# A change to a kernel

A Trainium2 kernel in Tile. Each change is traced through the code before it is run; then its result is given, and at the end why.

## The inputs

From the reference program:

~~~python
D_MODEL = 1024
BATCH = 1
SEQ = 512
DEPTH = 2
DEC_BATCH = 1
DEC_SEQ = 32
PAST_LEN = 512
CHUNK = 64
D_CONV = 1024
CONV_W = 3
N_HEADS = 16
QK_NOPE = 64
QK_ROPE = 32
V_HEAD = 64
Q_LORA = 384
KV_LORA = 256
D_FF = 2816
ROPE_THETA = 10000.0
EPS = 1e-6
Q_BLOCK = 128
ATTN_SCALE = (QK_NOPE + QK_ROPE) ** -0.5
NEG_INF = -1e30
D_IN = 3 * D_CONV + Q_LORA + KV_LORA + QK_ROPE + 2 * D_MODEL
kernel_name = "hybrid_shortconv_mla_stream_step"
_drawn_inputs = setup_inputs
def setup_inputs(seed: int = 0) -> dict:
    key = jax.random.key(seed)
    ks = jax.random.split(key, 24)
    f32 = jnp.float32
    def nrm(k, shape, scale):
        return jax.random.normal(k, shape, f32) * scale
    def gain(k, n):
        return 1.0 + 0.05 * jax.random.normal(k, (DEPTH, n), f32)
    return {
        "x_prompt": nrm(ks[0], (BATCH, SEQ, D_MODEL), 1.0),
        "x_sample": nrm(ks[1], (DEC_BATCH, DEC_SEQ, D_MODEL), 1.0),
        "state_conv": nrm(ks[2], (DEPTH, DEC_BATCH, CONV_W - 1, D_CONV), 1.0),
        "cache_ckv": nrm(ks[3], (DEPTH, DEC_BATCH, PAST_LEN, KV_LORA), 1.0),
        "cache_krope": nrm(ks[4], (DEPTH, DEC_BATCH, PAST_LEN, QK_ROPE), 1.0),
        "w_in": nrm(ks[5], (DEPTH, D_MODEL, D_IN), D_MODEL ** -0.5),
        "norm_attn_pre": gain(ks[6], D_MODEL),
        "norm_attn_post": gain(ks[7], D_MODEL),
        "norm_q": gain(ks[8], Q_LORA),
        "norm_kv": gain(ks[9], KV_LORA),
        "w_uq": nrm(ks[10], (DEPTH, Q_LORA, N_HEADS * (QK_NOPE + QK_ROPE)), Q_LORA ** -0.5),
        "w_ukv": nrm(ks[11], (DEPTH, KV_LORA, N_HEADS * (QK_NOPE + V_HEAD)), KV_LORA ** -0.5),
        "conv_w": nrm(ks[12], (DEPTH, CONV_W, D_CONV), CONV_W ** -0.5),
        "w_conv_out": nrm(ks[13], (DEPTH, D_CONV, D_MODEL), D_CONV ** -0.5),
        "w_attn_out": nrm(ks[14], (DEPTH, N_HEADS * V_HEAD, D_MODEL), (N_HEADS * V_HEAD) ** -0.5),
        "w_merge": nrm(ks[15], (DEPTH, D_MODEL, D_MODEL), D_MODEL ** -0.5),
        "norm_ffn_pre": gain(ks[16], D_MODEL),
        "norm_ffn_post": gain(ks[17], D_MODEL),
        "w_gate_up": nrm(ks[18], (DEPTH, D_MODEL, 2 * D_FF), D_MODEL ** -0.5),
        "w_down": nrm(ks[19], (DEPTH, D_FF, D_MODEL), D_FF ** -0.5),
    }
def setup_inputs(seed=0):
    import zlib
    import numpy as np
    out = dict(_drawn_inputs(seed))
    spreads = {}
    factors = {'norm_q': 7.212}
    for name, (base, spread) in spreads.items():
        noise = np.random.default_rng([zlib.crc32(name.encode()), seed]).standard_normal(out[name].shape)
        drawn = base * np.exp(spread * noise) if base else spread * noise
        out[name] = __import__('jax').numpy.asarray(drawn.astype(out[name].dtype))
    for name, factor in factors.items():
        out[name] = (out[name] * factor).astype(out[name].dtype)
    return out
~~~

## The kernel

This version passes the check below. Parts that the changes do not touch are left out, as marked.

~~~python
from contextlib import ExitStack
import concourse.bass as bass
import concourse.tile as tile
from concourse import mybir
from concourse._compat import with_exitstack
F32 = mybir.dt.float32
F32R = mybir.dt.float32r
I32 = mybir.dt.int32
AF = mybir.ActivationFunctionType
ALU = mybir.AluOpType
AX = mybir.AxisListType
P = 128
NL = 2
T = 544
TH = 272
NP = 512
NS = 32
PB = NP - TH
NC = 8
FFC = 22
EPS = 1e-6
QSCALE2 = 96.0
GO = {"attn_pre": 0, "attn_post": 8, "ffn_pre": 16, "ffn_post": 24, "q": 32, "kv": 35, "conv": 37}
NG = 61
VEC = {mybir.EngineType.DVE, mybir.EngineType.Activation}
TB3 = (0, 128, 144)
SHUF = [(i + 16) % 32 for i in range(32)]
# ... lines 28 to 52 left out
):
    nc = tc.nc
    pe, dve, act, pool = nc.tensor, nc.vector, nc.scalar, nc.gpsimd
    const = ctx.enter_context(tc.tile_pool(name="const", bufs=1))
    rawp = ctx.enter_context(tc.tile_pool(name="rawp", bufs=1))
    wp = ctx.enter_context(tc.tile_pool(name="wp", bufs=1))
    bp = ctx.enter_context(tc.tile_pool(name="bp", bufs=17))
    tp = ctx.enter_context(tc.tile_pool(name="tp", bufs=6))
    sp = ctx.enter_context(tc.tile_pool(name="sp", bufs=6))
    psp = ctx.enter_context(tc.tile_pool(name="psp", bufs=1, space=bass.MemoryType.PSUM))
    dramp = ctx.enter_context(tc.tile_pool(name="dramp", bufs=1, space=bass.MemoryType.DRAM))
    uid = [0]
    def nm(s):
        uid[0] += 1
        return f"{s}_{uid[0]}"
    def blk(shape, dt=F32, s="b"):
        return bp.tile(shape, dt, tag="b", name=nm(s))
    def tmp(shape, dt=F32, s="t"):
        return tp.tile(shape, dt, tag="t", name=nm(s))
    def small(shape, dt=F32, s="s"):
        return sp.tile(shape, dt, tag="s", name=nm(s))
    def tiny(shape, s="y"):
        return sp.tile(shape, F32, tag="y", name=nm(s), bufs=16)
    wide = [False]
    turn = [0]
    cnt = {}
    def ring(key, n):
        cnt[key] = cnt.get(key, -1) + 1
        return f"{key}{cnt[key] % n}"
    def bank(tag):
        t = ring(tag, {"d": 3, "s": 2, "t": 2, "v": 1}[tag])
        return psp.tile([P, 512], F32, tag=t, name=nm("ps_" + t))
    def psd(n=512):
        tag = "d"
        if wide[0]:
            tag = "dstdstd"[turn[0] % 7]
            turn[0] += 1
        return bank(tag)[:, :n]
    def f32(ap):
        return ap.bitcast(F32)
    ident = const.tile([P, P], F32, name="ident")
    ones = const.tile([P, P], F32, name="ones")
    cosT = const.tile([P, T], F32, name="cosT")
    sinT = const.tile([P, T], F32, name="sinT")
    gn = const.tile([P, NL, NG], F32, name="gn")
    histt = const.tile([P, NL, NC, 2], F32, name="histt")
# ... lines 99 to 101 left out
    x_mid = [dramp.tile([2, P, NC, TH], F32, name=f"x_mid{l}") for l in range(NL)]
    x_end = dramp.tile([2, P, NC, TH], F32, name="x_end")
    def g(l, key, c):
        return gn[:, l, GO[key] + c : GO[key] + c + 1]
    def split(hi, lo, src, eng_hi=None):
        act.copy(hi, src)
        dve.tensor_sub(lo, src, f32(hi))
    def raw_tile(spare=False):
        return blk([P, 1024], F32, "raw") if spare else rawp.tile([P, 1024], F32, tag=ring("raw", 2), name=nm("raw"))
    def w_tile(big):
        return blk([P, 2, 1024], F32R, "w") if big else wp.tile([P, 2, 1024], F32R, tag=ring("w", 3), name=nm("w"))
    def prep(src, width, big=False, spare=False):
        raw, w = raw_tile(spare), w_tile(big)
        nc.sync.dma_start(raw[:, :width], src)
        split(w[:, 0, :width], w[:, 1, :width], raw[:, :width])
        return w
    pre = {}
    def fetch(key, *args):
        if key not in pre:
            pre[key] = prep(*args)
    def take(key, *args):
        return pre.pop(key) if key in pre else prep(*args)
    feed, loaded, free, now = [], [], [0], [0]
    def load_next():
        key, src, width, gate = feed.pop(0)
        raw = raw_tile()
        nc.sync.dma_start(raw[:, :width], src)
        loaded.append((key, raw, width, gate, now[0]))
    def split_next():
        key, raw, width, gate, _ = loaded.pop(0)
        w = w_tile(gate is not None)
        split(w[:, 0, :width], w[:, 1, :width], raw[:, :width])
        pre[key] = w
        if gate is None:
            free[0] -= 1
    def tick():
        now[0] += 1
        if loaded and loaded[0][4] <= now[0] - 2 and (loaded[0][3]() if loaded[0][3] is not None else free[0] > 0):
            split_next()
        if feed and len(loaded) < 2:
            load_next()
    def claim(key):
        while key not in pre:
            if not loaded:
                load_next()
            split_next()
        return pre.pop(key)
    def mm3(ps, whi, wlo, xhi, xlo, first, last):
        pe.matmul(ps, lhsT=wlo, rhs=xhi, start=first, stop=False)
        pe.matmul(ps, lhsT=whi, rhs=xlo, start=False, stop=False)
        pe.matmul(ps, lhsT=whi, rhs=xhi, start=False, stop=last)
    def dense(ps, w, rhs, nk, off=0, k0=0, first=True, last=True):
        for k in range(nk):
            o = off + k * P
            mm3(ps, w[:, 0, o : o + P], w[:, 1, o : o + P], rhs[0][:, k0 + k, :], rhs[1][:, k0 + k, :],
                first and k == 0, last and k == nk - 1)
            if chains and (k % 4 == 3 or k == nk - 1):
                step()
    chains = []
    def step():
        with tc.high_priority(offset=100):
            for ch in list(chains):
                if next(ch, 0) == 0:
                    chains.remove(ch)
    def drain():
        while chains:
            step()
    class Acc:
        def __init__(self):
            self.t = None
            self.q = []
        def square(self, src):
            sq = small([P, TH], s="sq")
            act.activation(sq, src, AF.Square)
            self.q.append(sq)
        def merge(self):
            sq = self.q.pop(0)
            if self.t is None:
                self.t = sq
            else:
                n = small([P, TH], s="acc")
                dve.tensor_add(n, self.t, sq)
                self.t = n
        def add(self, src):
            self.square(src)
            self.merge()
    def rsqrt_cols(accs):
        n = 3 * len(accs)
        ps = psd(n)
# ... lines 191 to 208 left out
    def bcast(y, tag="v"):
        ps = bank(tag)[:, :TH]
        for b, o in enumerate(TB3):
            pe.transpose(ps[:, o : o + P], y[:, b : b + 1].to_broadcast([P, P]), ident)
        return ps
    FS = 1.0 / (NC * P)
    def stages(n, *fs):
        for t in range(n + len(fs) - 1):
            for d, f in enumerate(fs):
                if 0 <= t - d < n:
                    f(t - d)
    NW = NC // 2
    def pair(t, c):
        return t[:, 2 * c : 2 * c + 2, :]
    def wide_r(r):
        return r.unsqueeze(1).to_broadcast([P, 2, TH])
    class Acc2:
        def __init__(self):
            self.q = []
            self.w = None
            self.t = None
        def square(self, src):
            sq = tmp([P, 2, TH], s="sqw")
            act.activation(sq, src, AF.Square)
            self.q.append(sq)
        def merge(self):
            sq = self.q.pop(0)
            if self.w is None:
                self.w = sq
            else:
                dve.tensor_add(self.w, self.w, sq)
        def fold(self):
            self.t = small([P, TH], s="acc")
            dve.tensor_add(self.t, self.w[:, 0, :], self.w[:, 1, :])
    def norm_split(l, key, src, r):
        hi = blk([P, NC, TH], F32R, "hh")
        lo = blk([P, NC, TH], F32R, "hl")
        t = {}
        def scale(c):
            t[c] = tmp([P, 2, TH], s="hf")
            dve.tensor_mul(t[c], pair(src, c), wide_r(r))
            for e in range(2):
                act.mul(hi[:, 2 * c + e, :], t[c][:, e, :], g(l, key, 2 * c + e))
        def low(c):
            for e in range(2):
                cc = 2 * c + e
                dve.scalar_tensor_tensor(lo[:, cc, :], t[c][:, e, :], g(l, key, cc), f32(hi[:, cc, :]),
                                         op0=ALU.mult, op1=ALU.subtract)
        stages(NW, scale, low)
        return hi, lo
    def post_chain(pre_l, pre_key, m, acc, xb, x_dst, gaps, hf, full=None, raw=None, scales=None, keep=None):
        def pause(i):
            for _ in range(gaps[i]):
                yield
# ... lines 263 to 270 left out
        def scale(c):
            dve.tensor_mul(pair(m, c), pair(m, c), wide_r(r))
        def resid(c):
            dve.tensor_add(pair(xb, c), pair(m, c), pair(xb, c))
            (nc.scalar if pre_key is None else nc.gpsimd).dma_start(pair(x_dst, c), pair(xb, c))
            if pre_key is None:
                return
            if raw is not None:
                for k in (2 * c, 2 * c + 1):
                    act.mul(hi[:, k, :], xb[:, k, :], g(pre_l, pre_key, k))
            else:
                acc2.square(pair(xb, c))
        def low(c):
            for k in (2 * c, 2 * c + 1):
                dve.scalar_tensor_tensor(lo[:, k, :], xb[:, k, :], g(pre_l, pre_key, k), f32(hi[:, k, :]),
                                         op0=ALU.mult, op1=ALU.subtract)
            acc2.square(pair(xb, c))
# ... lines 288 to 312 left out
    class P1Src:
        def __init__(self, a, b):
            self.s = a, b
        def __contains__(self, hf):
            return hf in self.s[hf]
        def __getitem__(self, hf):
            return self.s[hf][hf]
    def first_chain(hf, raw, rr, full):
        xb = blk([P, NC, TH], F32, "x0")
        hi = blk([P, NC, TH], F32R, "gh")
        lo = blk([P, NC, TH], F32R, "gl")
        raw[hf] = hi, lo
        acc = Acc2()
        def load(q):
            nc.sync.dma_start(pair(xb, q), pair(x0[hf], q))
        def scale(q):
            for c in (2 * q, 2 * q + 1):
                act.mul(hi[:, c, :], xb[:, c, :], g(0, "attn_pre", c))
                dve.scalar_tensor_tensor(lo[:, c, :], xb[:, c, :], g(0, "attn_pre", c), f32(hi[:, c, :]),
                                         op0=ALU.mult, op1=ALU.subtract)
# ... lines 333 to 346 left out
    def rope_apply(xr):
        sh = tmp([P, T], s="sh")
        dve.stream_shuffle(sh, xr, SHUF)
        dve.tensor_mul(sh, sh, sinT)
        dve.tensor_mul(xr, xr, cosT)
        dve.tensor_add(xr, xr, sh)
# ... lines 353 to 357 left out
        raw, w = raw_tile(True), w_tile(False)
# ... lines 359 to 372 left out
    H = (0, 2, 3, 4, 6, 9, 10, 12, 14)
    F = (3, 3, 0, 2, 0)
    GM = ((1, 3, 8, 9, 0, 0), (7, 2, 10, 6, 0, 0))
    GD = ((1, 3, 5, 3, 0, 0), (2, 3, 7, 4, 1, 4))
    for l in range(NL):
# ... lines 378 to 392 left out
        def gate_u(ue, cs, hf, ps):
            if hf == 0:
                dve.tensor_mul(ue[:, 2 : 2 + TH], cs[0], ps)
            else:
                dve.tensor_mul(ue[:, 2 + TH : 2 + NP], cs[1][:, :PB], ps[:, :PB])
                dve.tensor_mul(ue[:, NP + 4 :], cs[1][:, PB:], ps[:, PB:])
# ... lines 399 to 424 left out
        def qk_norms(hf):
            qk[hf], qk[2 + hf] = rsqrt_cols([(acck[hf], 1.0 / 256, EPS), (accq[hf], QSCALE2 / 384, EPS * QSCALE2)])
        if l == 0:
            pend = []
            def evict(n):
                for _ in range(n):
                    p1_evict(*pend.pop(0))
# ... lines 432 to 447 left out
            def w3(m):
                if m == 5:
                    nc.sync.dma_start(cosT, rope[0])
                    nc.sync.dma_start(sinT, rope[1])
                fetch(("in", 0, m), w_in[0, m], 1024, True, m in (4, 5))
# ... lines 453 to 475 left out
        slot = [blk([P, 4, NP], F32R, f"slot{i}") for i in range(2)]
# ... lines 477 to 483 left out
        qsn = const.tile([P, 8, 64], F32, tag="qsn", name=nm("qsn"))
        pool.memset(qsn, 0.0)
        z = [blk([P, NC, TH], F32, "z") for _ in range(2)]
        ncv = const.tile([P, NC, 4], F32, name=f"ncv{l}")
        def conv_units():
            for i in range(NC):
# ... lines 490 to 504 left out
                L = NP + NS + 2
# ... lines 506 to 519 left out
        def gate_units():
            for hf in range(2):
                tg[hf] = blk([P, NC, TH], F32, "tg")
            for m in range(NC):
                wg = prep(w_in[l, 30 + m], 1024)
                for hf in range(2):
                    ps = psd(TH)
                    dense(ps, wg, h[hf], NC)
                    act.copy(tg[hf][:, m, :], ps)
                    yield
        def chain_units():
            yield from conv_units()
            yield from gate_units()
        du = chain_units()
        def fill(n=1):
            for _ in range(n):
                next(du, None)
# ... lines 537 to 540 left out
        for hf in range(2):
# ... lines 542 to 546 left out
        for hf in range(2):
# ... lines 548 to 562 left out
        cns = const.tile([NS, 2, 256], F32R, tag="cns", name=nm("cns"))
# ... lines 564 to 573 left out
        at = [blk([P, NC, TH], F32, "at") for _ in range(2)]
        TB = {(0, 1): (0, 0), (0, 0): (0, 256), (1, 0): (1, 0), (1, 1): (1, 256), (1, 2): (2, 256), (1, 3): (2, 0)}
        vs = {}
        def attn_group(r):
            wa = prep(w_a[l, r, :, 0:384], 384)
            xr = tmp([P, T], s="xr")
            for hf in range(2):
                ps = psd(TH)
                dense(ps, wa, qn[hf], 3)
                act.copy(xr[:, hf * TH : (hf + 1) * TH], ps)
            rope_apply(xr)
            split(rh, rl, xr[:, :NP])
            for i in range(4):
                s = slice(32 * i, 32 * i + 32)
                split(qbd[s, 0, r, s], qbd[s, 1, r, s], xr[s, NP:])
        def attn_v(r):
# ... lines 590 to 592 left out
            for t2 in range(2):
# ... lines 594 to 600 left out
                for t in range(2):
                    pr = ps[:, t * 256 : t * 256 + 256].rearrange("p (q e d) -> p q e d", q=2, e=2)
                    split(vq[:, 2 * t2 + t, :, 0::3, :], vq[:, 2 * t2 + t, :, 1:3, :], pr)
            vs[r] = v
        wbs = {}
        def prep_k(j):
            wb = wbs[j] = prep(w_b[l, j], 640)
            ps = psd(512)
            for k in range(2):
                o = 384 + k * P
                mm3(ps, wb[:, 0, o : o + P], wb[:, 1, o : o + P], c[:, 0, k, :NP], c[:, 1, k, :NP], k == 0, k == 1)
            for i in range(2):
                s = slice(64 * i, 64 * i + 64)
                split(slot[i][s, 2, :], slot[i][s, 3, :], ps[s, :])
                hq = 32 * ((2 * j + i) % 4)
                b0 = 64 if i == 0 else 0
                nc.gpsimd.dma_start(slot[i][b0 : b0 + 32, 0, :], rh[hq : hq + 32, :])
                nc.gpsimd.dma_start(slot[i][b0 : b0 + 32, 1, :], rl[hq : hq + 32, :])
        def prep_q(j):
            for hf in range(2):
                ps = psd(TH)
                dense(ps, wbs[j], qn[hf], 3)
                n = TH if hf == 0 else PB
                for i in range(2):
                    s = slice(64 * i, 64 * i + 64)
                    split(slot[i][s, 0, hf * TH : hf * TH + n], slot[i][s, 1, hf * TH : hf * TH + n], ps[s, :n])
                    if hf == 1:
                        act.copy(qsn[s, j, 32 * i : 32 * i + 32], ps[s, PB:])
        probs = {}
        last_exp = [None]
        def attn_s(k, qt):
            sl = slot[k % 2]
            n = (256, 256, 384, 512)[qt]
            nk = (qt + 1) * P
            ps = bank("s")
            q = slice(qt * P, qt * P + P)
            mm3(ps[:, :n], sl[:, 0, q], sl[:, 1, q], sl[:, 2, :n], sl[:, 3, :n], True, True)
            mx = tiny([P, 1])
            dve.tensor_reduce(mx, ps[:, :nk], axis=AX.X, op=ALU.max, negate=True)
            pr = tmp([P, NP], s="pr")
            sm = tiny([P, 1])
            act.activation(pr[:, :nk], ps[:, :nk], AF.Exp, bias=mx, accum_out=sm)
# ... lines 643 to 646 left out
        TP = (((1, 1, 1), (2, 0, 0), (3, 1, 0)),
              ((0, 2, 0), (1, 3, 0), (2, 2, 1), (3, 3, 1)),
              ((1, 3, 3), (2, 2, 2), (3, 3, 2)))
        def attn_t(b):
            pt = bank("t")
            for o, qt, kt in TP[b]:
                pe.transpose(pt[:, o * P : o * P + P], probs[qt][:, kt * P : kt * P + P], ident)
            o = 0 if b == 1 else P
            split(pth[:, b, o:], ptl[:, b, o:], pt[:, o:])
        def attn_pv(k):
            j, i = k // 2, k % 2
# ... lines 658 to 660 left out
            for qp in range(2):
                nkt = 2 + 2 * qp
                for kt in range(nkt):
# ... lines 664 to 667 left out
                    pe.matmul(out, lhsT=both, rhs=pth[:, b, o : o + 256], start=False, stop=kt == nkt - 1)
            s, low = slice(64 * i, 64 * i + 64), slice(64 - 64 * i, P - 64 * i)
            rest = tmp([P, NP], s="rest")
            act.copy(rest[s, :], pv[low, :])
            dve.tensor_add(at[0][s, j, :], pv[s, :TH], rest[s, :TH])
            dve.tensor_add(at[1][s, j, :PB], pv[s, TH:], rest[s, TH:])
# ... lines 674 to 680 left out
        for k in range(16):
            if k == 12:
                krc = tmp([P, NP], s="krc")
                nc.gpsimd.dma_start(krc, krope_t[l])
                split(krs[:, 0, :NP], krs[:, 1, :NP], krc)
            attn_s(k, 0)
            attn_s(k, 1)
# ... lines 688 to 690 left out
            attn_t(0)
            if k % 4 == 0 and k > 0:
                attn_v(k // 4)
            if k % 2 == 1 and k < 15:
                prep_k(k // 2 + 1)
            if k % 4 == 2 and k < 14:
                attn_group(k // 4 + 1)
            fill()
            attn_t(1)
            attn_t(2)
            if k % 2 == 1 and k < 15:
                prep_q(k // 2 + 1)
            if k in H:
                fill()
            attn_pv(k)
        nc.gpsimd.dma_start(conv_out[l], ncv)
        ct = blk([P, 2, 2, T], F32R, "ct")
        cn = blk([P, 2, 4, 256], F32R, "cn")
        for src, dst in ((ckv_t, ct[:, :, :, :NP]), (ckv_n, cn)):
            raw = rawp.tile([P, 1024], F32, tag=ring("raw", 2), name=nm("raw"))
            nc.sync.dma_start(raw, src[l])
            rr = raw.rearrange("p (a b) -> p a b", a=2 if src is ckv_t else 4)
            split(dst[:, 0], dst[:, 1], rr)
        act.copy(ct[:, :, :, NP:], f32(c[:, :, :, NP:]))
        qcs, prs, ptss = {}, {}, {}
        def smp_q(hh):
            uk = rawp.tile([P, 4, 256], F32, tag=ring("raw", 2), name=nm("uk"))
            nc.sync.dma_start(uk, w_ukt[l, hh])
            qc = blk([P, 2, 2, 256], F32R, "qc")
            for m in range(2):
                ps = psd(256)
                for j in range(4):
                    pe.matmul(ps[:, j * 64 : j * 64 + 64], lhsT=uk[:, j, m * P : m * P + P],
                              rhs=qsn[:, 4 * hh + j, :], start=True, stop=True)
                split(qc[:, 0, m, :], qc[:, 1, m, :], ps)
            qcs[hh] = qc
        def smp_s(hh, gi):
            qc = qcs[hh]
            gg = slice(gi * P, gi * P + P)
            pr = tmp([P, T], s="prs")
            mxs, pss, sms = [], [], []
            for n0 in (0, TH):
                ps = bank("s")[:, :TH]
                ns = slice(n0, n0 + TH)
                for k in range(2):
                    mm3(ps, qc[:, 0, k, gg], qc[:, 1, k, gg], ct[:, 0, k, ns], ct[:, 1, k, ns], k == 0, False)
                mm3(ps, qbd[:, 0, 2 * hh + gi], qbd[:, 1, 2 * hh + gi], krs[:, 0, ns], krs[:, 1, ns], False, True)
                mx = tiny([P, 1])
                dve.tensor_reduce(mx, ps, axis=AX.X, op=ALU.max, negate=True)
                mxs.append(mx)
                pss.append(ps)
            mx = tiny([P, 1])
            dve.tensor_tensor(mx, mxs[0], mxs[1], op=ALU.min)
            for i, n0 in enumerate((0, TH)):
                sm = tiny([P, 1])
                last_exp[0] = act.activation(pr[:, n0 : n0 + TH], pss[i], AF.Exp, bias=mx, accum_out=sm)
                sms.append(sm)
            sm = tiny([P, 1])
            dve.tensor_add(sm, sms[0], sms[1])
            rs = tiny([P, 1])
            dve.reciprocal(rs, sm)
            dve.tensor_scalar_mul(pr, pr, rs)
            prs[gi] = pr
        def smp_t(hh, gi):
            gg = slice(gi * P, gi * P + P)
            if gi == 0:
                ptss[hh] = (blk([P, 2, 4, 256], F32R, "pts"), tmp([NS, 2, 256], F32R, s="pte"))
            pts, pte = ptss[hh]
            pr = prs[gi]
            pt = bank("t")
            for kt in range(4):
                pe.transpose(pt[:, kt * P : kt * P + P], pr[:, kt * P : kt * P + P], ident)
            p4 = pt.rearrange("p (k n) -> p k n", k=4)
            split(pts[:, 0, :, gg], pts[:, 1, :, gg], p4)
            pt = bank("t")
            pe.transpose(pt[:NS, :P], pr[:, NP:], ident)
            split(pte[:, 0, gg], pte[:, 1, gg], pt[:NS, :P])
        cxs = {}
        def smp_c(hh):
            pts, pte = ptss[hh]
            cx = tmp([P, 2, 256], s="cx")
            for m in range(2):
                ps = psd(256)
                mo = slice(m * P, m * P + P)
                for kt in range(4):
                    mm3(ps, cn[:, 0, kt, mo], cn[:, 1, kt, mo], pts[:, 0, kt, :], pts[:, 1, kt, :], kt == 0, False)
                mm3(ps, cns[:, 0, mo], cns[:, 1, mo], pte[:, 0, :], pte[:, 1, :], False, True)
                act.copy(cx[:, m, :], ps)
            cxs[hh] = cx
        def smp_v(hh):
            uv = rawp.tile([P, 2, 512], F32, tag=ring("raw", 2), name=nm("uv"))
            nc.sync.dma_start(uv, w_uv[l, hh])
            ps = psd(256)
            for j in range(4):
                for m in range(2):
                    pe.matmul(ps[:, j * 64 : j * 64 + 64], lhsT=uv[:, m, j * P : j * P + P],
                              rhs=cxs[hh][:, m, j * 64 : j * 64 + 64], start=m == 0, stop=m == 1)
            p4 = ps.rearrange("p (j i q) -> p j i q", j=4, i=2)
            for i in range(2):
                s = slice(64 * i, 64 * i + 64)
                act.copy(at[1][s, 4 * hh : 4 * hh + 4, PB:], p4[s, :, i, :])
        def expand(src, dst):
            for hf in range(2):
                hi = blk([P, NC, TH], F32R, "xh")
                lo = blk([P, NC, TH], F32R, "xl")
                for q in range(4):
                    s = slice(2 * q, 2 * q + 2)
                    split(hi[:, s, :], lo[:, s, :], src[hf][:, s, :])
                dst.append((hi, lo))
        zz, aa = [], []
        smp_q(0)
# ... lines 802 to 826 left out
        with tc.issue_after(last_exp[0].ins):
            for hf in range(2):
                for q in range(4):
                    s = slice(2 * q, 2 * q + 2)
                    act.activation(tg[hf][:, s, :], tg[hf][:, s, :], AF.Sigmoid)
        for m in range(NC):
            wo = prep(w_mix[l, m], 1024)
            for hf in range(2):
                ps = psd(TH)
                dense(ps, wo, zz[hf], NC)
                dve.tensor_mul(tg[hf][:, m, :], tg[hf][:, m, :], ps)
        mxb = [(blk([P, NC, TH], F32R, "mh"), blk([P, NC, TH], F32R, "ml")) for _ in range(2)]
        for m in range(NC):
            wg = prep(w_in[l, 38 + m], 1024)
            sg = [None, None]
            for hf in range(2):
                ps = psd(TH)
                dense(ps, wg, h[hf], NC)
                sg[hf] = small([P, TH], s="sg")
                act.activation(sg[hf], ps, AF.Sigmoid)
            wo = prep(w_mix[l, 8 + m], 1024)
            for hf in range(2):
                ps = psd(TH)
                dense(ps, wo, aa[hf], NC)
                dve.tensor_mul(sg[hf], sg[hf], ps)
                dve.tensor_add(sg[hf], sg[hf], tg[hf][:, m, :])
                split(mxb[hf][0][:, m, :], mxb[hf][1][:, m, :], sg[hf])
        def tail(units, key, widths, rhs, l, post_key, pre_l, pre_key, x_src, x_dst, gaps, outs, before=None):
            mres = [blk([P, NC, TH], F32, "m") for _ in range(2)]
            accs = [Acc(), Acc()]
            ws = {}
            left = [NC, NC]
            for n, (m, hf) in enumerate(units):
                left[hf] -= 1
                ps = psd(TH)
                if before is not None:
                    before(m, hf)
                for pi, wdt in enumerate(widths):
                    if (m, pi) not in ws:
                        ws[(m, pi)] = claim((key, m, pi))
                    dense(ps, ws[(m, pi)], rhs(hf, pi), wdt // P, first=pi == 0, last=pi == len(widths) - 1)
                    if (m, 1 - hf) not in units[n + 1 :] or (m, hf) == (5, 0) and len(widths) > 1:
                        del ws[(m, pi)]
                        if key == "mg" and m < 3 or key == "dn" and m != 6:
                            free[0] += 1
                    if pi < len(widths) - 1:
                        tick()
                done.add((key, m, hf))
                if accs[hf].q:
                    accs[hf].merge()
                accs[hf].square(ps)
                act.mul(mres[hf][:, m, :], ps, g(l, post_key, m))
                if left[hf] == 0:
                    accs[hf].merge()
                if (key, m, hf) == ("mg", 0, 1):
                    act.activation(tiny([P, 1]), ones[:, 0:1], AF.Silu)
                tick()
                if left[hf] == 0:
                    xb = blk([P, NC, TH], F32, "xb")
                    for q in range(NW):
                        nc.gpsimd.dma_start(pair(xb, q), pair(x_src(hf), q))
                    chains.append(post_chain(pre_l, pre_key, mres[hf], accs[hf], xb, x_dst(hf), gaps[hf], hf, **outs[hf]))
        done = set()
        last = l == NL - 1
        GR, GN = 4, 6
        DW = (1024, 1024, 768)
        def after(*u):
            return lambda: u in done
        def w_g(j, gate):
            return ("gu", j), w_gu[l, j], 1024, gate
        def w_d(m, gate):
            return [(("dn", m, p), w_dn[l, m, :, 1024 * p : 1024 * p + DW[p]], DW[p], gate) for p in range(3)]
        feed += [(("mg", m, 0), w_mix[l, 16 + m], 1024, None if m < 3 else lambda: True) for m in range(8)]
        feed += [w_g(j, None) for j in range(3)] + [w_g(j, after("mg", j, 1)) for j in range(3, 2 * GR)]
        feed += [w_g(j, None) for j in range(2 * GR, 2 * GN)]
        xs = x0 if l == 0 else x_end
        r2 = tmp([P, 2, TH], s="r2")
        vec = tc.manual_schedule(engines=VEC)
        vec.__enter__()
        free[0] = 3
        load_next()
        for _ in range(3):
            load_next()
            split_next()
        load_next()
        now[0] += 1
        units = [(m, hf) for hf in range(2) for m in range(8)]
        h2, ready, keep = {}, set(), {}
        tail(units, "mg", (1024,), lambda hf, pi: mxb[hf], l, "attn_post", l, "ffn_pre",
                  lambda hf: xs[hf], lambda hf: x_mid[l][hf], GM,
                  [dict(raw=h2, scales=(r2, ready), keep=keep)] * 2)
        fx = [[blk([P, n, TH], F32, "fx") for n in (8, 8, 6)] for _ in range(2)]
        wg, held, sls = {}, [], {}
        def gate(i, hf, ps):
            sl = small([P, TH], s="sl")
            dve.tensor_mul(sl, ps, r2[:, hf, :])
            act.activation(sl, sl, AF.Silu)
            sls[(i, hf)] = sl
        def up(i, hf, ps):
            sl = sls[(i, hf)]
            dve.tensor_mul(sl, sl, r2[:, hf, :])
            dve.tensor_mul(fx[hf][i // 8][:, i % 8, :], sl, ps)
        xf = {}
        later = []
        def form(name, k, src):
            if name not in xf:
                xf[name] = blk([P, 2, 4, TH], F32R, "xf")
            hi, lo = xf[name][:, 0, k : k + 2, :], xf[name][:, 1, k : k + 2, :]
            act.copy(hi, src)
            while later:
                later.pop(0)()
            later.append(lambda: dve.tensor_sub(lo, src, f32(hi)))
        def x_forms():
            def quarter(hf, half, k):
                return keep[hf][:, 4 * half + k : 4 * half + k + 2, :]
            for hf in range(2):
                while hf not in ready:
                    yield False
                for half in range(2):
                    for k in (0, 2):
                        q = quarter(hf, half, k)
                        for e in range(2):
                            c = 4 * half + k + e
                            dve.scalar_tensor_tensor(q[:, e, :], q[:, e, :], g(l, "ffn_pre", c), r2[:, hf, :],
                                                     op0=ALU.mult, op1=ALU.mult)
                        if hf == 0 or half == 1:
                            form(("B11", "B21", "", "B22")[2 * hf + half], k, q)
                        yield True
            b11, b21, b12, b22 = [lambda k, hf=hf, half=half: quarter(hf, half, k) for hf in range(2) for half in range(2)]
            for name, o, x, y, op in (("T1", b11, b11, b12, ALU.subtract), ("T3", b12, b22, b12, ALU.subtract),
                                      ("T2", b22, b22, b11, ALU.add), ("T4", b21, b22, b21, ALU.subtract)):
                for k in (0, 2):
                    dve.tensor_tensor(o(k), x(k), y(k), op=op)
                    form(name, k, o(k))
                    yield True
            while later:
                later.pop(0)()
        NB = FFC - GN
        NQ = 7 * NB
        LEAD = 10
        wt, raws_ = {}, {}
        wlater = []
        def w_load(b, part):
            def src(u, half):
                return w_gu[l, 2 * (GN + b) + u, :, 512 * half : 512 * half + 512]
            if part == 0:
                gs = rawp.tile([P, 1024], F32, tag=ring("raw", 2), name=nm("raw"))
                s1 = tmp([P, 512], s="s1")
                g0, s3 = gs[:, 0:512], gs[:, 512:1024]
                nc.sync.dma_start(g0, src(0, 0))
                nc.sync.dma_start(s1, src(1, 0))
                nc.sync.dma_start(s3, src(1, 0))
                nc.gpsimd.dma_start(s1, src(1, 1), accum_op=ALU.add)
                nc.gpsimd.dma_start(s3, src(0, 0), accum_op=ALU.add)
                raws_[b] = {"g0": g0, "s1": s1, "s3": s3}
            else:
                for key, u in (("g1", 0), ("u1", 1)):
                    t = tmp([P, 512], s=key)
                    nc.sync.dma_start(t, src(u, 1))
                    raws_[b][key] = t
        def w_form(q):
            return [wt[q // 2][:, e, 512 * (q % 2) : 512 * (q % 2) + 512] for e in range(2)]
        def produce(q):
            if q >= NQ:
                return
            b, f = q // 7, q % 7
            rw = raws_[b]
            if f == 1:
                rw["s2"] = tmp([P, 512], s="s2")
                dve.tensor_add(rw["s2"], rw["s1"], rw["g0"])
            elif f == 5:
                dve.tensor_add(rw["s2"], rw["s2"], rw["g1"])
            src = rw[("g0", "s2", "s3", "s1", "g1", "s2", "u1")[f]]
            if q % 2 == 0:
                n = q // 2
                wt[n] = w_tile(n % 2 == 1 or n == 0 or 2 * n >= NQ - 3)
            hi, lo = w_form(q)
            act.copy(hi, src)
            while wlater:
                wlater.pop(0)()
            wlater.append(lambda: dve.tensor_sub(lo, src, f32(hi)))
            if q == NQ - 1:
                wlater.pop(0)()
            if f == 2 and b + 1 < NB:
                w_load(b + 1, 0)
            if f == 4 and b + 1 < NB:
                w_load(b + 1, 1)
        runs = [(i, hf) for hf in range(2) for i in range(GR)] + [(i, hf) for i in range(GR, GN) for hf in range(2)]
        xg = x_forms()
        xdone, xq = [False], [0]
        for n, (i, hf) in enumerate(runs):
            while hf not in h2:
                step()
            pss = []
            for u in range(2):
                if (i, u) not in wg:
                    wg[(i, u)] = claim(("gu", 2 * i + u))
                ps = psd(TH)
                dense(ps, wg[(i, u)], h2[hf], NC)
                if hf == 1 and not 3 <= 2 * i + u < 2 * GR:
                    free[0] += 1
                pss.append(ps)
                if hf in ready:
                    while held:
                        a = held.pop(0)
                        gate(a[0], a[1], a[2][0])
                        up(a[0], a[1], a[2][1])
                    if u == 0:
                        gate(i, hf, ps)
                    else:
                        if (i, hf) not in sls:
                            gate(i, hf, pss[0])
                        up(i, hf, ps)
                tick()
                d = 2 * n + u - 4 * GR
                if n >= GR - 1:
                    for _ in range(2):
                        if next(xg, None) is None:
                            break
                if d == 1:
                    w_load(0, 0)
                    w_load(0, 1)
                if 3 <= d:
                    for _ in range(2):
                        produce(xq[0])
                        xq[0] += 1
            if (i, hf) not in sls:
                held.append((i, hf, pss))
        for _ in xg:
            pass
        while chains:
            step()
        for m in (0, 1, 2, 3, 4, 5, 6, 7, 5):
            feed += w_d(m, None if m != 6 else after("dn", 3, 0))
        if not last:
            feed += [(("in", l + 1, m), w_in[l + 1, m], 1024, after("dn", 7, 0) if m < 8 else None) for m in range(10)]
        ff = [[(blk([P, n, TH], F32R, "fh"), blk([P, n, TH], F32R, "fl")) for n in (8, 8, 6)] for _ in range(2)]
        def f_split(hf, gi, k):
            s = slice(k, k + 2)
            split(ff[hf][gi][0][:, s, :], ff[hf][gi][1][:, s, :], fx[hf][gi][:, s, :])
        todo = [(hf, gi, k) for hf in range(2) for gi, n in enumerate((8, 8, 6)) for k in range(0, n, 2)]
        while xq[0] < LEAD:
            produce(xq[0])
            xq[0] += 1
        order = ("B11", "T2", "T3", "T1", "B21", "B22", "T4")
        for b in range(NB):
            i = GN + b
            f0, f1 = [fx[hf][i // 8][:, i % 8, :] for hf in range(2)]
            for f in range(7):
                q = 7 * b + f
                ps = psd(TH)
                hi, lo = w_form(q)
                x = xf[order[f]]
                for k in range(4):
                    s = slice(k * P, k * P + P)
                    mm3(ps, hi[:, s], lo[:, s], x[:, 0, k, :], x[:, 1, k, :], k == 0, k == 3)
                if f == 0:
                    u1 = small([P, TH], s="u1")
                    act.copy(u1, ps)
                elif f == 1:
                    u2 = small([P, TH], s="u2")
                    dve.tensor_sub(u2, u1, ps)
                elif f == 2:
                    u3 = small([P, TH], s="u3")
                    dve.tensor_add(u3, u2, ps)
                elif f == 3:
                    c22 = small([P, TH], s="c22")
                    dve.tensor_add(c22, u3, ps)
                    dve.tensor_add(u2, u2, ps)
                elif f == 4:
                    dve.tensor_add(u1, u1, ps)
                    act.activation(u1, u1, AF.Silu)
                elif f == 5:
                    dve.tensor_add(u2, u2, ps)
                    act.activation(u2, u2, AF.Silu)
                else:
                    dve.tensor_add(u3, u3, ps)
                    dve.scalar_tensor_tensor(f0, u3, -1.0, u1, op0=ALU.mult, op1=ALU.mult)
                    dve.scalar_tensor_tensor(f1, c22, -1.0, u2, op0=ALU.mult, op1=ALU.mult)
                produce(q + LEAD)
                e = q - NQ
                if e in (-9, -8, -6, -3):
                    load_next()
                if e in (-7, -4, -1):
                    split_next()
                if e in (-5, -3, -2):
                    f_split(*todo.pop(0))
        free[0] = 0
        def f_splits(m, hf):
            while todo and todo[0][0] == hf:
                f_split(*todo.pop(0))
        units = [(m, hf) for m in range(5) for hf in range(2)] + [(5, 0), (6, 0), (7, 0), (7, 1), (6, 1), (5, 1)]
        h, raws, sready = {}, {}, set()
        outs = [{}, {}]
        if not last:
            rr = tmp([P, 2, TH], s="rr")
            outs = [dict(full=h), dict(full=h, raw=raws, scales=(rr, sready))]
        tail(units, "dn", DW, lambda hf, pi: ff[hf][pi], l, "ffn_post", l + 1, None if last else "attn_pre",
             lambda hf: x_mid[l][hf], lambda hf: y_out[hf] if last else x_end[hf], GD, outs, f_splits)
        if last:
            drain()
            vec.__exit__(None, None, None)
def _layout(inputs):
    import numpy as np
    d = {k: np.asarray(v) for k, v in inputs.items()}
    def tiles(w, mt):
        k, n = w.shape
        return np.ascontiguousarray(w.reshape(k // P, P, n // mt, mt).transpose(2, 1, 0, 3)).reshape(n // mt, P, -1)
    def halves(x):
        return np.ascontiguousarray(x.reshape(2, TH, NC, P).transpose(0, 3, 2, 1))
    a = {}
    a["x0"] = halves(np.concatenate([d["x_prompt"][0], d["x_sample"][0]], axis=0))
    a["hist"] = np.ascontiguousarray(d["state_conv"][:, 0].reshape(NL, 2, NC, P).transpose(3, 0, 2, 1))
    gl = []
    for k in ("norm_attn_pre", "norm_attn_post", "norm_ffn_pre", "norm_ffn_post", "norm_q", "norm_kv"):
        gl.append(d[k].reshape(NL, -1, P).transpose(2, 0, 1))
    gl.append(d["conv_w"].reshape(NL, 3, NC, P).transpose(3, 0, 2, 1).reshape(P, NL, 24))
    a["gains"] = np.ascontiguousarray(np.concatenate(gl, axis=2))
    pos = np.arange(T, dtype=np.float32)
# ... lines 1146 to 1148 left out
    a["rope"] = np.stack([np.tile(np.concatenate([cos, cos]), (4, 1)), np.tile(np.concatenate([-sin, sin]), (4, 1))]).astype(np.float32)
# ... lines 1150 to 1159 left out
    a["krope_t"] = np.ascontiguousarray(np.tile(d["cache_krope"][:, 0].transpose(0, 2, 1), (1, 4, 1)))
    win, wa, wb, wmix, wgu, wdn, wukt, wuv = ([] for _ in range(8))
    for l in range(NL):
        w = d["w_in"][l]
        cols = [w[:, 3072:3712], np.tile(w[:, 3712:3744], (1, 4))]
        for i in range(NC):
            cols += [w[:, o + i * P : o + i * P + P] for o in (1024, 2048, 0)]
        cols += [w[:, 3744:4768], w[:, 4768:5792]]
        win.append(tiles(np.concatenate(cols, axis=1), P))
        uq = d["w_uq"][l].reshape(384, 16, 96)
        ukv = d["w_ukv"][l].reshape(256, 16, 128)
# ... lines 1171 to 1173 left out
        vv = np.ascontiguousarray(ukv[:, :, 64:]).reshape(256, 1024)
        wa.append(np.concatenate([qr, tiles(vv, 256)], axis=2))
        wb.append(np.concatenate([qnp, tiles(kn.reshape(256, 1024), P)], axis=2))
        wmix.append(np.concatenate([tiles(d[k][l], P) for k in ("w_conv_out", "w_attn_out", "w_merge")], axis=0))
        gu = tiles(d["w_gate_up"][l], P)
        wgu.append(np.stack([gu[:FFC], gu[FFC:]], axis=1).reshape(2 * FFC, P, 1024))
        wdn.append(tiles(d["w_down"][l], P))
        wukt.append(kn.reshape(256, 2, 4, P).transpose(1, 3, 2, 0).reshape(2, P, 4, 256))
        wuv.append(vv.reshape(2, P, 2, 512).transpose(2, 1, 0, 3))
    for k, v in (("w_in", win), ("w_a", wa), ("w_b", wb), ("w_mix", wmix), ("w_gu", wgu), ("w_dn", wdn), ("w_ukt", wukt), ("w_uv", wuv)):
        a[k] = np.ascontiguousarray(np.stack(v))
    return a
_OUTS = [("y_out", (2, P, NC, TH)), ("conv_out", (NL, P, NC, 4)), ("ckv_out", (NL, P, 2, T)), ("kr_out", (NL, 32, T))]
def kernel(**inputs):
# ... lines 1188 to 1193 left out
    for name, v in a.items():
        arrays[f"in_{name}"] = v
        args.append(nc.dram_tensor(f"in_{name}", v.shape, F32, kind="ExternalInput").ap())
    for name, shape in _OUTS:
        args.append(nc.dram_tensor(f"out_{name}", shape, F32, kind="ExternalOutput").ap())
    with tile.TileContext(nc, schedule_with_timeline_sim=True) as tc, tc.manual_schedule(engines={mybir.EngineType.SP, mybir.EngineType.Pool, mybir.EngineType.PE}):
        kernel_body(tc, *args)
    r = run_bass_kernel_spmd(nc, [arrays], core_ids=[0]).results[0]
# ... lines 1202 to 1205 left out
    def o(v):
        return np.ascontiguousarray(v)
# ... lines 1208 to 1210 left out
~~~

## The check

Each version is built for the chip and then run in the instruction-level simulator with its race detector on. The run must end, and the outputs must be finite and agree with the reference within bounds. A version can fail by a data race, a semaphore race, a deadlock, NaN or inf, wrong values, a read of memory that it has not written, or a refusal by the build. The simulator fills memory that was never written with NaN and refuses most reads of bytes that still belong to an earlier tile. Tile gives a tile its slot at its first write; tiles of one tag take their slots in the order in which the code first writes them, while other ready work may be reordered; a deadlock over slots is found when the kernel is built. The race detector takes semaphore waits and drains, with what follows from them, as order. Queue order serves between TensorE's matmuls and transposes, except in the row-tile case below; on another engine it does not order a compute instruction's write after an earlier compute instruction's read, whatever the distance. It also counts as data races, when nothing orders them, two engines on one PSUM bank and 32-partition quadrant, reads included; two matmuls from different row tiles of one tiling mode into one bank and quadrant; and two Pool instructions in which different Q7 cores both read or both write the same 16 partitions, the cores being counted from each operand's start partition. A wait on an engine's compute instruction covers its earlier compute instructions. Most reads of SBUF or PSUM bytes last written under another tensor's name are refused, padding included.

## Change 1, to the kernel above

~~~diff
--- before.py
+++ after.py
@@ -915,7 +915,7 @@
         tail(units, "mg", (1024,), lambda hf, pi: mxb[hf], l, "attn_post", l, "ffn_pre",
                   lambda hf: xs[hf], lambda hf: x_mid[l][hf], GM,
                   [dict(raw=h2, scales=(r2, ready), keep=keep)] * 2)
-        fx = [[blk([P, n, TH], F32, "fx") for n in (8, 8, 6)] for _ in range(2)]
+        fx = [blk([P, 4, 2, TH], F32, "fx") for _ in range((FFC + 3) // 4)]
         wg, held, sls = {}, [], {}
         def gate(i, hf, ps):
             sl = small([P, TH], s="sl")
@@ -925,7 +925,7 @@
         def up(i, hf, ps):
             sl = sls[(i, hf)]
             dve.tensor_mul(sl, sl, r2[:, hf, :])
-            dve.tensor_mul(fx[hf][i // 8][:, i % 8, :], sl, ps)
+            dve.tensor_mul(fx[i // 4][:, i % 4, hf, :], sl, ps)
         xf = {}
         later = []
         def form(name, k, src):
@@ -962,55 +962,43 @@
             while later:
                 later.pop(0)()
         NB = FFC - GN
-        NQ = 7 * NB
-        LEAD = 10
-        wt, raws_ = {}, {}
+        wt, rws = {}, {}
         wlater = []
-        def w_load(b, part):
+        def w_load(b):
             def src(u, half):
                 return w_gu[l, 2 * (GN + b) + u, :, 512 * half : 512 * half + 512]
-            if part == 0:
-                gs = rawp.tile([P, 1024], F32, tag=ring("raw", 2), name=nm("raw"))
-                s1 = tmp([P, 512], s="s1")
-                g0, s3 = gs[:, 0:512], gs[:, 512:1024]
-                nc.sync.dma_start(g0, src(0, 0))
-                nc.sync.dma_start(s1, src(1, 0))
-                nc.sync.dma_start(s3, src(1, 0))
-                nc.gpsimd.dma_start(s1, src(1, 1), accum_op=ALU.add)
-                nc.gpsimd.dma_start(s3, src(0, 0), accum_op=ALU.add)
-                raws_[b] = {"g0": g0, "s1": s1, "s3": s3}
-            else:
-                for key, u in (("g1", 0), ("u1", 1)):
-                    t = tmp([P, 512], s=key)
-                    nc.sync.dma_start(t, src(u, 1))
-                    raws_[b][key] = t
-        def w_form(q):
-            return [wt[q // 2][:, e, 512 * (q % 2) : 512 * (q % 2) + 512] for e in range(2)]
-        def produce(q):
-            if q >= NQ:
+            ra = blk([P, 2048], F32, "ra")
+            g0, s3, s2, s1 = [ra[:, o : o + 512] for o in range(0, 2048, 512)]
+            nc.sync.dma_start(s1, src(1, 0))
+            nc.sync.dma_start(s3, src(1, 0))
+            nc.sync.dma_start(s2, src(0, 0))
+            nc.sync.dma_start(g0, src(0, 0))
+            nc.gpsimd.dma_start(s1, src(1, 1), accum_op=ALU.add)
+            nc.gpsimd.dma_start(s3, src(0, 0), accum_op=ALU.add)
+            nc.gpsimd.dma_start(s2, s1, accum_op=ALU.add)
+            rb = rawp.tile([P, 1024], F32, tag=ring("raw", 2), name=nm("raw"))
+            nc.sync.dma_start(rb[:, 0:512], src(0, 1))
+            u1 = tmp([P, 512], s="u1")
+            nc.sync.dma_start(u1, src(1, 1))
+            rws[b] = ra, rb, u1
+        def produce(n):
+            b, j = n // 4, n % 4
+            if b >= NB:
                 return
-            b, f = q // 7, q % 7
-            rw = raws_[b]
-            if f == 1:
-                rw["s2"] = tmp([P, 512], s="s2")
-                dve.tensor_add(rw["s2"], rw["s1"], rw["g0"])
-            elif f == 5:
-                dve.tensor_add(rw["s2"], rw["s2"], rw["g1"])
-            src = rw[("g0", "s2", "s3", "s1", "g1", "s2", "u1")[f]]
-            if q % 2 == 0:
-                n = q // 2
-                wt[n] = w_tile(n % 2 == 1 or n == 0 or 2 * n >= NQ - 3)
-            hi, lo = w_form(q)
-            act.copy(hi, src)
+            ra, rb, u1 = rws[b]
+            if j == 2:
+                dve.tensor_add(rb[:, 512:1024], ra[:, 1024:1536], rb[:, 0:512])
+            src = (ra[:, 0:1024], ra[:, 1024:2048], rb, u1)[j]
+            wd = 512 if j == 3 else 1024
+            w = wt[n] = w_tile(n % 5 < 2 or b == NB - 1)
+            act.copy(w[:, 0, :wd], src)
             while wlater:
                 wlater.pop(0)()
-            wlater.append(lambda: dve.tensor_sub(lo, src, f32(hi)))
-            if q == NQ - 1:
+            wlater.append(lambda: dve.tensor_sub(w[:, 1, :wd], src, f32(w[:, 0, :wd])))
+            if n == 4 * NB - 1:
                 wlater.pop(0)()
-            if f == 2 and b + 1 < NB:
-                w_load(b + 1, 0)
-            if f == 4 and b + 1 < NB:
-                w_load(b + 1, 1)
+            if j == 2 and b + 2 < NB:
+                w_load(b + 2)
         runs = [(i, hf) for hf in range(2) for i in range(GR)] + [(i, hf) for i in range(GR, GN) for hf in range(2)]
         xg = x_forms()
         xdone, xq = [False], [0]
@@ -1044,12 +1032,12 @@
                         if next(xg, None) is None:
                             break
                 if d == 1:
-                    w_load(0, 0)
-                    w_load(0, 1)
-                if 3 <= d:
-                    for _ in range(2):
-                        produce(xq[0])
-                        xq[0] += 1
+                    w_load(0)
+                if d in (3, 5, 6, 7):
+                    produce(xq[0])
+                    xq[0] += 1
+                if d == 7:
+                    w_load(1)
             if (i, hf) not in sls:
                 held.append((i, hf, pss))
         for _ in xg:
@@ -1063,53 +1051,45 @@
         ff = [[(blk([P, n, TH], F32R, "fh"), blk([P, n, TH], F32R, "fl")) for n in (8, 8, 6)] for _ in range(2)]
         def f_split(hf, gi, k):
             s = slice(k, k + 2)
-            split(ff[hf][gi][0][:, s, :], ff[hf][gi][1][:, s, :], fx[hf][gi][:, s, :])
+            split(ff[hf][gi][0][:, s, :], ff[hf][gi][1][:, s, :], fx[2 * gi + k // 4][:, k % 4 : k % 4 + 2, hf, :])
         todo = [(hf, gi, k) for hf in range(2) for gi, n in enumerate((8, 8, 6)) for k in range(0, n, 2)]
-        while xq[0] < LEAD:
-            produce(xq[0])
-            xq[0] += 1
-        order = ("B11", "T2", "T3", "T1", "B21", "B22", "T4")
+        order = ("B11", "T3", "T2", "T1", "B21", "B22", "T4")
         for b in range(NB):
             i = GN + b
-            f0, f1 = [fx[hf][i // 8][:, i % 8, :] for hf in range(2)]
+            sl, up2 = tmp([P, 2, TH], s="slp"), tmp([P, 2, TH], s="upp")
+            banks = {}
             for f in range(7):
-                q = 7 * b + f
-                ps = psd(TH)
-                hi, lo = w_form(q)
+                n = 4 * b + f // 2
+                ps = banks[f] = psd(TH)
+                w, o = wt[n], 512 * (f % 2)
                 x = xf[order[f]]
                 for k in range(4):
-                    s = slice(k * P, k * P + P)
-                    mm3(ps, hi[:, s], lo[:, s], x[:, 0, k, :], x[:, 1, k, :], k == 0, k == 3)
+                    s = slice(o + k * P, o + k * P + P)
+                    mm3(ps, w[:, 0, s], w[:, 1, s], x[:, 0, k, :], x[:, 1, k, :], k == 0, k == 3)
                 if f == 0:
-                    u1 = small([P, TH], s="u1")
-                    act.copy(u1, ps)
-                elif f == 1:
-                    u2 = small([P, TH], s="u2")
-                    dve.tensor_sub(u2, u1, ps)
+                    act.copy(sl[:, 0, :], ps)
                 elif f == 2:
-                    u3 = small([P, TH], s="u3")
-                    dve.tensor_add(u3, u2, ps)
+                    dve.tensor_sub(sl[:, 1, :], sl[:, 0, :], ps)
+                    dve.tensor_add(up2[:, 0, :], sl[:, 1, :], banks[1])
                 elif f == 3:
-                    c22 = small([P, TH], s="c22")
-                    dve.tensor_add(c22, u3, ps)
-                    dve.tensor_add(u2, u2, ps)
+                    dve.tensor_add(up2[:, 1, :], up2[:, 0, :], ps)
+                    dve.tensor_add(sl[:, 1, :], sl[:, 1, :], ps)
                 elif f == 4:
-                    dve.tensor_add(u1, u1, ps)
-                    act.activation(u1, u1, AF.Silu)
+                    dve.tensor_add(sl[:, 0, :], sl[:, 0, :], ps)
                 elif f == 5:
-                    dve.tensor_add(u2, u2, ps)
-                    act.activation(u2, u2, AF.Silu)
-                else:
-                    dve.tensor_add(u3, u3, ps)
-                    dve.scalar_tensor_tensor(f0, u3, -1.0, u1, op0=ALU.mult, op1=ALU.mult)
-                    dve.scalar_tensor_tensor(f1, c22, -1.0, u2, op0=ALU.mult, op1=ALU.mult)
-                produce(q + LEAD)
-                e = q - NQ
-                if e in (-9, -8, -6, -3):
+                    dve.tensor_add(sl[:, 1, :], sl[:, 1, :], ps)
+                    act.activation(sl, sl, AF.Silu)
+                elif f == 6:
+                    dve.tensor_add(up2[:, 0, :], up2[:, 0, :], ps)
+                    dve.scalar_tensor_tensor(fx[i // 4][:, i % 4, :, :], up2, -1.0, sl, op0=ALU.mult, op1=ALU.mult)
+                if f in (1, 3, 5, 6):
+                    produce(n + 4)
+                e = f if b == NB - 1 else -1
+                if b == NB - 2 and f in (4, 6) or e in (1, 4, 6):
                     load_next()
-                if e in (-7, -4, -1):
+                if e in (0, 3, 5):
                     split_next()
-                if e in (-5, -3, -2):
+                if e in (1, 2, 4, 5):
                     f_split(*todo.pop(0))
         free[0] = 0
         def f_splits(m, hf):
~~~

### Trace

1. Hunks in order.
- a. `fx` becomes 6 tiles `[P,4,2,TH]`, tag "b", 8704 B each.
- b. `up` writes `fx[i // 4][:, i % 4, hf, :]`.
- c. `w_load(b)` takes `ra` (tag "b", 8192 B), `rb` (ring raw0/raw1) and `u1` (tag "t"); `s2` is formed by an accumulating DMA. `produce(n)` fills one weight tile, big when `n % 5 < 2 or b == NB - 1`, and calls `w_load(b + 2)` at `j == 2`.
- d. Prologue: `w_load(0)` at d=1, `produce` at d=3,5,6,7, `w_load(1)` at d=7.
- e. `f_split` index, new `order`, paired `sl`/`up2` (tag "t"), `banks[1]` read one step late, new tail timing.

post_chain is partly left out; the verdict does not rest on it.

2. Do the `fx` indices agree? The writer puts column i at `fx[i//4][i%4]`. The reader wants i = 8gi+k and reads `fx[2gi + k//4][k%4 : k%4+2]`. For gi=2, k=4 this is fx[5] rows 0,1, i=20,21, written at b=14,15. The early splits at b=15 read fx[0] and fx[1], complete since b=1. Consistent.

3. Does the algebra survive? `ra` is laid out g0, s3, s2, s1, and `rb` holds g1 and s2+g1. Then f=0..6 pair g0·B11, s3·T3, s2·T2, s1·T1, g1·B21, (s2+g1)·B22, u1·T4, the old pairs with f=1 and f=2 swapped. `sl[:,1]` = P0−P2, `up2[:,0]` = that + P1, `up2[:,1]` = `up2[:,0]` + P3, taken before P6 is added. These equal u2, u3 and c22. `s2` = g0 + s1, because `dma_start(s2, s1, accum_op=ALU.add)` follows the accumulation into `s1` and Tile orders the overlapping ranges. The Trainium skill, "DMA: Bandwidth & Descriptors", ties accumulation to the GpSimd queue, and that queue issues it.

4. PSUM: `banks[1]` is read at f=2. The "d" ring has 3 tags, so f=1's tag returns no earlier than f=4. Each new DVE instruction has at most one PSUM input. No conflict here.

5. Ring "w". With d = 2n+u−16, small weights gu 8, 9, 10, 11 sit in tags a, b, c, a and are last used at d=2, 3, 6, 7. `produce(2)` at d=6 takes b, `produce(3)` at d=7 takes c, `produce(4)` takes a. Later, small tile m takes the tag of m−5 at the latest, and `produce(m)` comes after the last use of m−4. Tiles 57, 58, 59 are finished in b=14, before the three `split_next` calls of b=15. The ring never waits backwards.

6. Order of the `w_load` calls in the prologue. `xq` runs 0,1,2,3 at d=3,5,6,7. `produce(2)` at d=6 has b=0, j=2, so `if j == 2 and b + 2 < NB: w_load(b + 2)` fires there. The code order is therefore w_load(0) at d=1, w_load(2) at d=6, w_load(1) at d=7.

7. Can a `load_next` shift the raw ring between them? `tick` loads whenever fewer than 2 are loaded. `free` rises after gu 0, 1, 2 are used at runs n=4,4,5, which lets gu 8, 9, 10 be split, so gu 11, the last feed entry, is loaded well before d=1. The feed is refilled only after the loop, and `tick` is not called in the b loop. The ring then gives: rb(0)=X, rb(2)=Y, rb(1)=X, rb(3)=Y, rb(4)=X.

8. rb(2) on Y follows the raw tile of gu 11, split by d=5. rb(1) on X follows rb(0), whose deferred `tensor_sub` is issued by `produce(3)` just before. Both are free in time.

9. rb(3): issued by `produce(6)` at b=0, f=5 (n=2, n+4=6, j=2, `w_load(3)`). Tag Y has one buffer (`rawp` bufs=1) and holds rb(2). The readers of rb(2) are in `produce(10)` at b=1, f=5 (`dve.tensor_add(rb[:, 512:1024], ...)`, `act.copy(w[:, 0, :wd], src)`) and the deferred subtraction in `produce(11)` at b=1, f=6. So `nc.sync.dma_start(rb[:, 0:512], src(0, 1))` cannot get its slot until the end of b=1.

10. Is that a stall or a cycle? SP is under `manual_schedule`, so the next SP instruction, `nc.sync.dma_start(u1, src(1, 1))` for block 3, stands behind it. That DMA is the first write of u1(3), tag "t". The next first write in tag "t" in code order is `act.copy(sl[:, 0, :], ps)` at b=1, f=0, followed by `up2` at f=2. Tiles of one tag are first written in code order, so sl(1) waits for u1(3). ACT and DVE are under `vec = tc.manual_schedule(engines=VEC)`, so the `act.copy` of `produce(10)` stands behind the copy into sl(1). The chain is: sl(1) waits for u1(3), u1(3) for the rb(3) DMA, that DMA for the release of rb(2), the release for `produce(10)`'s copy, that copy for sl(1). The cycle is closed and does not depend on timing.

11. Does the steady state share the fault? w_load(5) at b=2, f=5 takes Y from rb(3), last read at b=2, f=6, with no tag-"t" first write by ACT or DVE in between. It resolves within the block. Only the swapped prologue order produces the cycle.

12. Slots of tag "t" (6). At b=0, f=2 the live tiles are u1(1), u1(2), sl, up2; u1(0) was last read at f=1 and `r2` in the runs loop. Adding u1(3) makes 5. No shortage.

13. Slots of tag "b" (17). At d=7: h2[1] 2, xf 7, fx 2, wt0 and wt1 2, and at most three `ra`, 16 in all. At b=14, f=6: xf 7, fx 6, wt60..63 4, exactly 17, with ra(15) last read at f=5. At b=15, f=1 the first `f_split` needs 2 slots, and B11, T3 and wt60 are released by then. Tile sizes stay within the former maxima (8704 B for "b", 2192 B for "t"), so SBUF does not grow.

14. Tail of the raw ring: `load_next` at b=14, f=4 follows rb(14), finished in b=13; at f=6 it follows rb(15), whose subtraction `produce(63)` has just issued. Three loads minus three splits plus two leave 2 loaded for `tail`.

15. Weighing. Indices, algebra, PSUM use, the "w" ring and the slot counts close. The one fault found is the slot cycle of step 10, caused by w_load(2) preceding w_load(1). It holds on every schedule and should be found when the kernel is built, before any simulation. The expected outcome is a deadlock.

Verdict before the run: it deadlocks (chance of passing: 14 in 100).

### Result

The version deadlocked.

~~~text
DeadlockException: Deadlock detected!
Tile raw_1184_8276 (needed by I-8277, InstDMACopy from kernel.py::980) is waiting for a slot of tag 'raw1' of pool 'rawp' (bufs=1); all of that tag's slots are held by raw_1153_8112.
If the tiles on a line above must be live at the same time, raise bufs= for their tag or give some of them another tag.
  line 1179, in kernel: with tile.TileContext(nc, schedule_with_timeline_sim=True) as tc, tc.manual_schedule(engines={mybir.EngineType.SP, mybir.EngineType.Pool, mybir.EngineType.PE}):
~~~

## Trying a fix

Step 10 found this fault. The message's raw_1184_8276 on 'raw1' is rb(3), requested in block 0, and its holder raw_1153_8112 is rb(2), because w_load(2) at d=6 precedes w_load(1) at d=7. The repair calls w_load(1) before produce(2) at d=6.

~~~diff
--- before.py
+++ after.py
@@ -1034,9 +1034,9 @@
                 if d == 1:
                     w_load(0)
+                if d == 6:
+                    w_load(1)
                 if d in (3, 5, 6, 7):
                     produce(xq[0])
                     xq[0] += 1
-                if d == 7:
-                    w_load(1)
             if (i, hf) not in sls:
                 held.append((i, hf, pss))
~~~

The loads now run 0, 1, 2, 3, so rb(3) replaces rb(1), last read by the subtraction that produce(7) issues in block 0, before sl(1). rb(2) waits for rb(0), freed by produce(3) at d=7, with no tag-"t" tile between. Tag "b" reaches at most 17 at d=6 even with both kept tiles live, because produce(2) releases ra(0) before ra(2) is needed. A second fault in the long rewritten loop remains possible but less likely. Chance of passing: 80 in 100.

The patched version passed the check.

The run confirms that the build and the simulated check accept the new call order; no chip ran it. The patch cures the fault and gives up nothing of the change. The forecast's "no tag-"t" tile between" is false: the `u1` of `w_load(2)` stands there, harmlessly, since no ACT or DVE instruction first writes a tag-"t" tile there. Its count of at most 17 rests on left-out lines and is not proven.

## Why change 1 failed

The rule that decides is in the check's description: tiles of one tag are first written in the order of the code. Together with the kept orders of SP and ACT it makes a late `rb` load hold up the tag-"t" tiles of the next block.

Before the change `produce` loaded only block b + 1, and only block 0 was loaded by hand, so the loads ran in block order and the two raw tags alternated.

On a chip. The build stops while the instructions are being ordered, so no program exists and nothing reaches a chip.

The trace in hindsight. The verdict was right, and the run of the failing version bears out steps 6, 7, 9 and 10 as far as the shared raw tag. Step 4 rests on `wide[0]` keeping its start value, which no printed line changes but a left-out one could; step 13 left out the `keep` tiles, which come from the partly left-out post_chain. The patched version differs only in where `w_load(1)` stands, which settles indices, algebra and PSUM use for the simulator and shows that the 17 "b" slots suffice, though not that exactly 17 are live. The link through tag "t" in step 10 is not confirmed by the message. The trace named no second fault, and none appeared.

To carry over. When a prologue calls a loader by hand and a helper also triggers it (`w_load(b + 2)`), list the calls in code order and assign the ring tags. For each reuse of a bufs=1 tag, check that the holder's last read does not depend on anything queued behind the waiting load.
